# Attention value product: meta-token V layout, packed meta-probability transpose, and the accumulation in `values`

A Trainium2 kernel in Tile, reviewed for correctness before it was run.

## The reference

~~~python
import math
import jax, jax.numpy as jnp
from jax import lax
import numpy as np
D_MODEL = 1024
BATCH = 1
SEQ = 1024
DEPTH = 1
N_META = 16
HEAD_DIM = 64
N_Q_HEADS = 16
N_KV_HEADS = 4
GQA_GROUP = N_Q_HEADS // N_KV_HEADS
WINDOW = 128
SSM_WIDTH = D_MODEL
SSM_GROUP_CH = 16
SSM_GROUPS = SSM_WIDTH // SSM_GROUP_CH
SSM_STATE = 64
D_FF = -(-8 * D_MODEL // (3 * 256)) * 256
Q_W = N_Q_HEADS * HEAD_DIM
KV_W = N_KV_HEADS * HEAD_DIM
IN_COLS = Q_W + 2 * KV_W + SSM_WIDTH + 2 * D_MODEL
EPS = 1e-6
DT_MIN = 1e-3
DT_MAX = 1e-1
kernel_name = "hybrid_swa_sink_s5_gated_block"
def rmsnorm(x, g):
    xf = x.astype(jnp.float32)
    xf = xf * lax.rsqrt(jnp.mean(xf * xf, axis=-1, keepdims=True) + EPS)
    return (xf * g.astype(jnp.float32)).astype(x.dtype)
def softmax_with_sink(s, sink):
    sink = sink.astype(jnp.float32)[:, :, None, None]
    m = jnp.maximum(jnp.max(s, axis=-1, keepdims=True), sink)
    e = jnp.exp(s - m)
    return e / (jnp.sum(e, axis=-1, keepdims=True) + jnp.exp(sink - m))
def sliding_window_attention(q, k, v, sinks):
    b, L = q.shape[0], q.shape[1]
    n_blk = (L - N_META) // WINDOW
    scale = HEAD_DIM ** -0.5
    sink = sinks.reshape(N_KV_HEADS, GQA_GROUP)
    qm = q[:, :N_META].reshape(b, N_META, N_KV_HEADS, GQA_GROUP, HEAD_DIM)
    km, vm = k[:, :N_META], v[:, :N_META]
    s_m = jnp.einsum('bqkrd,bskd->bkrqs', qm, km, preferred_element_type=jnp.float32) * scale
    causal = jnp.tril(jnp.ones((N_META, N_META), dtype=bool))
    s_m = jnp.where(causal, s_m, -jnp.inf)
    p_m = softmax_with_sink(s_m, sink).astype(v.dtype)
    o_m = jnp.einsum('bkrqs,bskd->bqkrd', p_m, vm).reshape(b, N_META, Q_W)
    qb = q[:, N_META:].reshape(b, n_blk, WINDOW, N_KV_HEADS, GQA_GROUP, HEAD_DIM)
    kb = k[:, N_META:].reshape(b, n_blk, WINDOW, N_KV_HEADS, HEAD_DIM)
    vb = v[:, N_META:].reshape(b, n_blk, WINDOW, N_KV_HEADS, HEAD_DIM)
    pad = ((0, 0), (1, 0), (0, 0), (0, 0), (0, 0))
    k_prev = jnp.pad(kb[:, :-1], pad)
    v_prev = jnp.pad(vb[:, :-1], pad)
    meta_shape = (b, n_blk, N_META, N_KV_HEADS, HEAD_DIM)
    k_win = jnp.concatenate([jnp.broadcast_to(km[:, None], meta_shape), k_prev, kb], axis=2)
    v_win = jnp.concatenate([jnp.broadcast_to(vm[:, None], meta_shape), v_prev, vb], axis=2)
    s = jnp.einsum('bnqkrd,bnskd->bnkrqs', qb, k_win, preferred_element_type=jnp.float32) * scale
    qi = jnp.arange(WINDOW)[:, None]
    kj = jnp.arange(WINDOW)[None, :]
    blk = jnp.arange(n_blk)[:, None, None]
    meta_vis = jnp.ones((n_blk, WINDOW, N_META), dtype=bool)
    prev_vis = (kj > qi)[None] & (blk > 0)
    cur_vis = jnp.broadcast_to((kj <= qi)[None], (n_blk, WINDOW, WINDOW))
    mask = jnp.concatenate([meta_vis, prev_vis, cur_vis], axis=-1)
    s = jnp.where(mask[None, :, None, None], s, -jnp.inf)
    p = softmax_with_sink(s, sink).astype(v.dtype)
    o_r = jnp.einsum('bnkrqs,bnskd->bnqkrd', p, v_win).reshape(b, n_blk * WINDOW, Q_W)
    return jnp.concatenate([o_m, o_r], axis=1)
def s5_ssm(u, lam_re, lam_im, log_dt, b_re, b_im, c_re, c_im, d_skip):
    bsz, L = u.shape[0], u.shape[1]
    uf = u.astype(jnp.float32)
    ug = uf.reshape(bsz, L, SSM_GROUPS, SSM_GROUP_CH)
    dt = jnp.exp(log_dt.astype(jnp.float32))[:, None]
    lr, li = lam_re.astype(jnp.float32), lam_im.astype(jnp.float32)
    mag = jnp.exp(lr * dt)
    ar, ai = mag * jnp.cos(li * dt), mag * jnp.sin(li * dt)
    den = lr * lr + li * li
    nr, ni = ar - 1.0, ai
    fr, fi = (nr * lr + ni * li) / den, (ni * lr - nr * li) / den
    br, bi = b_re.astype(jnp.float32), b_im.astype(jnp.float32)
    bbar_re = fr[..., None] * br - fi[..., None] * bi
    bbar_im = fr[..., None] * bi + fi[..., None] * br
    xr = jnp.einsum('gpc,blgc->blgp', bbar_re, ug)
    xi = jnp.einsum('gpc,blgc->blgp', bbar_im, ug)
    a_re = jnp.broadcast_to(ar[None, None], (1, L, SSM_GROUPS, SSM_STATE))
    a_im = jnp.broadcast_to(ai[None, None], (1, L, SSM_GROUPS, SSM_STATE))
    def combine(e1, e2):
        a1r, a1i, b1r, b1i = e1
        a2r, a2i, b2r, b2i = e2
        return (a1r * a2r - a1i * a2i,
                a1r * a2i + a1i * a2r,
                a2r * b1r - a2i * b1i + b2r,
                a2r * b1i + a2i * b1r + b2i)
    _, _, sr, si = lax.associative_scan(combine, (a_re, a_im, xr, xi), axis=1)
    y = (jnp.einsum('gcp,blgp->blgc', c_re.astype(jnp.float32), sr)
         - jnp.einsum('gcp,blgp->blgc', c_im.astype(jnp.float32), si))
    y = y.reshape(bsz, L, SSM_WIDTH) + d_skip.astype(jnp.float32) * uf
    return y
def setup_inputs(seed: int = 0) -> dict:
    key = jax.random.key(seed)
    ks = jax.random.split(key, 24)
    f32 = jnp.float32
    nrm = lambda k, shape, s: jax.random.normal(k, shape, f32) * s
    gain = lambda k, shape: 1.0 + 0.02 * jax.random.normal(k, shape, f32)
    n_idx = jnp.arange(SSM_STATE, dtype=f32)
    return {
        "x": nrm(ks[0], (BATCH, SEQ, D_MODEL), 1.0),
        "meta_tokens": nrm(ks[1], (N_META, D_MODEL), 1.0),
        "norm_mix": gain(ks[2], (DEPTH, D_MODEL)),
        "w_in": nrm(ks[3], (DEPTH, D_MODEL, IN_COLS), D_MODEL ** -0.5),
        "q_norm": gain(ks[4], (DEPTH, HEAD_DIM)),
        "k_norm": gain(ks[5], (DEPTH, HEAD_DIM)),
        "attn_sinks": nrm(ks[6], (DEPTH, N_Q_HEADS), 0.5),
        "lam_re": -0.5 + nrm(ks[7], (DEPTH, SSM_GROUPS, SSM_STATE), 0.01),
        "lam_im": math.pi * n_idx + nrm(ks[8], (DEPTH, SSM_GROUPS, SSM_STATE), 0.01),
        "log_dt": jax.random.uniform(ks[9], (DEPTH, SSM_GROUPS), f32, math.log(DT_MIN), math.log(DT_MAX)),
        "ssm_b_re": nrm(ks[10], (DEPTH, SSM_GROUPS, SSM_STATE, SSM_GROUP_CH), (2 * SSM_GROUP_CH) ** -0.5),
        "ssm_b_im": nrm(ks[11], (DEPTH, SSM_GROUPS, SSM_STATE, SSM_GROUP_CH), (2 * SSM_GROUP_CH) ** -0.5),
        "ssm_c_re": nrm(ks[12], (DEPTH, SSM_GROUPS, SSM_GROUP_CH, SSM_STATE), (2 * SSM_STATE) ** -0.5),
        "ssm_c_im": nrm(ks[13], (DEPTH, SSM_GROUPS, SSM_GROUP_CH, SSM_STATE), (2 * SSM_STATE) ** -0.5),
        "ssm_d": nrm(ks[14], (DEPTH, SSM_WIDTH), 1.0),
        "w_glu": nrm(ks[15], (DEPTH, SSM_WIDTH, 2 * D_MODEL), SSM_WIDTH ** -0.5),
        "attn_branch_norm": gain(ks[16], (DEPTH, D_MODEL)),
        "ssm_branch_norm": gain(ks[17], (DEPTH, D_MODEL)),
        "w_out": nrm(ks[18], (DEPTH, D_MODEL, D_MODEL), D_MODEL ** -0.5),
        "norm_ffn": gain(ks[19], (DEPTH, D_MODEL)),
        "w_ffn_in": nrm(ks[20], (DEPTH, D_MODEL, 2 * D_FF), D_MODEL ** -0.5),
        "w_ffn_out": nrm(ks[21], (DEPTH, D_FF, D_MODEL), D_FF ** -0.5),
    }
def reference(x, meta_tokens, norm_mix, w_in, q_norm, k_norm, attn_sinks, lam_re, lam_im, log_dt,
              ssm_b_re, ssm_b_im, ssm_c_re, ssm_c_im, ssm_d, w_glu, attn_branch_norm, ssm_branch_norm,
              w_out, norm_ffn, w_ffn_in, w_ffn_out):
    b = x.shape[0]
    meta = jnp.broadcast_to(meta_tokens.astype(x.dtype)[None], (b, N_META, D_MODEL))
    h = jnp.concatenate([meta, x], axis=1)
    L = h.shape[1]
    offs = np.cumsum([Q_W, KV_W, KV_W, SSM_WIDTH, D_MODEL]).tolist()
    for i in range(DEPTH):
        xn = rmsnorm(h, norm_mix[i])
        proj = xn @ w_in[i]
        q, k, v, u, g_att, g_ssm = jnp.split(proj, offs, axis=-1)
        q = rmsnorm(q.reshape(b, L, N_Q_HEADS, HEAD_DIM), q_norm[i])
        k = rmsnorm(k.reshape(b, L, N_KV_HEADS, HEAD_DIM), k_norm[i])
        v = v.reshape(b, L, N_KV_HEADS, HEAD_DIM)
        attn = sliding_window_attention(q, k, v, attn_sinks[i])
        y = s5_ssm(u, lam_re[i], lam_im[i], log_dt[i], ssm_b_re[i], ssm_b_im[i],
                   ssm_c_re[i], ssm_c_im[i], ssm_d[i])
        z = jax.nn.gelu(y).astype(h.dtype)
        za, zb = jnp.split(z @ w_glu[i], 2, axis=-1)
        ssm = za * jax.nn.sigmoid(zb)
        merged = (jax.nn.sigmoid(g_att) * rmsnorm(attn, attn_branch_norm[i])
                  + jax.nn.sigmoid(g_ssm) * rmsnorm(ssm, ssm_branch_norm[i]))
        h = h + merged @ w_out[i]
        hn = rmsnorm(h, norm_ffn[i])
        gate, up = jnp.split(hn @ w_ffn_in[i], 2, axis=-1)
        h = h + (jax.nn.silu(gate) * up) @ w_ffn_out[i]
    return h[:, N_META:]
_drawn_inputs = setup_inputs
def setup_inputs(seed=0):
    import zlib
    import numpy as np
    out = dict(_drawn_inputs(seed))
    spreads = {}
    factors = {'norm_mix': 2.837,
     'q_norm': 6.578,
     'k_norm': 5.64,
     'attn_sinks': 8.0,
     'lam_re': 8.0,
     'ssm_b_re': 2.708,
     'ssm_b_im': 2.736,
     'ssm_c_re': 2.701,
     'ssm_c_im': 2.689,
     'attn_branch_norm': 6.016,
     'ssm_branch_norm': 5.989,
     'norm_ffn': 4.592}
    for name, (base, spread) in spreads.items():
        noise = np.random.default_rng([zlib.crc32(name.encode()), seed]).standard_normal(out[name].shape)
        drawn = base * np.exp(spread * noise) if base else spread * noise
        out[name] = __import__('jax').numpy.asarray(drawn.astype(out[name].dtype))
    for name, factor in factors.items():
        out[name] = (out[name] * factor).astype(out[name].dtype)
    return out
~~~

## The kernel before

This version passed the check below.

Parts that the change does not touch are left out, as marked.

~~~python
from contextlib import ExitStack
import concourse.bass as bass
import concourse.tile as tile
from concourse import mybir
from concourse.masks import make_identity
from concourse._compat import with_exitstack
F32 = mybir.dt.float32
F32R = mybir.dt.float32r
I32 = mybir.dt.int32
BF16 = mybir.dt.bfloat16
AF = mybir.ActivationFunctionType
ALU = mybir.AluOpType
AX = mybir.AxisListType
PSUM = bass.MemoryType.PSUM
P = 128
D = 1024
KB = D // P
NMETA = 16
T = 8
NCH = 130
HD = 64
NQ = 16
NKV = 4
GRP = 64
SSM_P = 64
DFF = 2816
NFF = DFF // P
EPS = 1e-6
NEG = -3.0e38
NPRE = 4
GAT = (22, 27, 31)
CK, CV, CU, CGA, CGS = 1024, 1280, 1536, 2560, 3584
MAGIC = 12582912.0
PI = 3.141592653589793
# ... lines 35 to 39 left out
ORDER = ("11", "12", "2", "3", "1", "22", "4")
@with_exitstack
def hybrid_layer_kernel(ctx: ExitStack, tc: tile.TileContext, x, meta_tokens, norm_mix, w_in, q_norm, k_norm,
# ... lines 43 to 47 left out
    def sbuf(name, bufs, side="left"):
        return tc.tile_pool(name=name, bufs=bufs, side=side, reuse_waits="tile")
# ... lines 50 to 52 left out
    ps = ctx.enter_context(tc.tile_pool(name="ps", bufs=1, space=PSUM))
    BANKS = {"m": 2, "s": 2, "x": 3, "q": 1}
    turn = [0]
    def bank(name, tag=None):
# ... lines 57 to 59 left out
        return ps.tile([P, 512], F32, tag=tag, bufs=BANKS[tag], name=name)
# ... lines 61 to 71 left out
    ident = const.tile([P, P], F32, name="ident")
    make_identity(nc, ident)
    ones = const.tile([P, P], F32R, name="ones")
    nc.vector.memset(ones.bitcast(F32), 1.0 / D)
    a8 = const.tile([P, 4, GRP // 2], F32, name="a8")
    a16 = const.tile([P, 4, GRP // 2], F32, name="a16")
    a32 = const.tile([P, 4, GRP // 2], F32, name="a32")
    gq = const.tile([P, 1], F32, name="gq")
    gk = const.tile([P, 1], F32, name="gk")
    nsink = const.tile([P, NQ], F32, name="nsink")
    def w_tile(src, shape, name, lo=None, pool=pool_r):
        raw = pool.tile([P, 1024], F32, tag="raw", name=f"raw_{name}")
        nc.sync.dma_start(out=raw.rearrange("p (a b) -> p a b", a=shape[0]), in_=src)
        hi = pool_w.tile([P, 1024], F32R, tag="w", name=f"wh_{name}")
        lw = pool_w.tile([P, 1024], F32R, tag="w", name=f"wl_{name}")
        nc.scalar.copy(hi, raw)
        (lo or nc.gpsimd).tensor_tensor(out=lw, in0=raw, in1=hi.bitcast(F32), op=ALU.subtract)
        return tuple(t.rearrange("p (a b) -> p a b", a=shape[0]) for t in (hi, lw))
    def w_cols(w, c0, n, name, lo=None, pools=(pool_r,)):
        per = 1024 // n
        parts = []
        for i in range(KB // per):
            src = w[i * per * P:(i + 1) * per * P, c0:c0 + n].rearrange("(a p) n -> p a n", p=P)
            parts.append(w_tile(src, (per, n), f"{name}_{i}", lo, pools[i % len(pools)]))
        return lambda kb, part: parts[kb // per][part][:, kb % per, :]
    PASSES = ((0, 0), (0, 1), (1, 0))
    def mm3(o, lhs, rhs, n):
        for kb in range(n):
            for i, (a, b) in enumerate(PASSES):
                nc.tensor.matmul(o, lhs(kb, a), rhs(kb, b),
                                 start=(kb == 0 and i == 0), stop=(kb == n - 1 and i == 2))
    def half_a(name, n=512, pool=None):
        return (pool or pool_a).tile([P, 4, n], F32R, tag="a", name=name)
    class Rows:
        def __init__(self, name, n=512):
            self.t = [half_a(f"{name}_{i}", n) for i in range(2)]
        def __getitem__(self, at):
            p, k, c = at
            if isinstance(k, int):
                return self.t[k // 4][p, k % 4, c]
            assert k.start % 4 == 0 and k.stop == k.start + 4
            return self.t[k.start // 4][p, :, c]
    def new_a(name, n=512):
        return [[Rows(f"{name}{h}{p}", n) for p in range(2)] for h in range(2)]
    def rsqrt(ms, rows, n, pool, name):
        def t(nm, dt=F32):
            return pool.tile([P, n], dt, tag=f"rs_{nm}{n}", name=f"rs_{nm}_{name}")[:rows]
# ... lines 119 to 129 left out
    def rsqrt1(ms, rows, pool, name):
        def t(nm, dt=F32):
            return pool.tile([P, 1], dt, tag=f"rs_{nm}1", name=f"rs_{nm}_{name}")[:rows]
# ... lines 133 to 142 left out
    def norm_T(src, rows, gain, emit, pool, name, bufs=2):
        ss = pool.tile([P, 1], F32, tag="ss", name=f"ss_{name}")
        xs = pool.tile([P, D], F32, tag="xs", bufs=bufs, name=f"xs_{name}")
# ... lines 146 to 149 left out
        for i in range(2):
            pt = bank(f"nt_{name}_{i}", "x")
            for k in range(4):
                nc.tensor.transpose(pt[:, k * P:k * P + rows], xs[:rows, (4 * i + k) * P:(4 * i + k + 1) * P],
                                    ident[:rows, :rows])
            emit(i, pt.rearrange("p (k n) -> p k n", k=4)[:, :, :rows])
    def split_into(dst, col, rows):
        def emit(i, pt):
            split(*(dst[p][:, 4 * i:4 * i + 4, col:col + rows] for p in range(2)), pt)
        return emit
    def split(hi, lo, src):
        nc.scalar.copy(hi, src)
        nc.vector.tensor_tensor(out=lo, in0=src, in1=hi.bitcast(F32), op=ALU.subtract)
    def step(o, v, a, g0, pool):
        n = o.shape[3]
        for k in range(2):
            m = pool.tile([P, 2, 4, NCH // 2], F32, tag="cm", name=f"cm{k}")[:, :, :, :n]
# ... lines 167 to 170 left out
            else:
                nc.vector.tensor_tensor(out=o[:, 0], in0=o[:, 0], in1=m[:, 1], op=ALU.add)
                nc.vector.tensor_tensor(out=o[:, 1], in0=o[:, 1], in1=m[:, 0], op=ALU.add)
    xn = new_a("xn", 528)
    kvp_cm = sbuf("kvp", 1, "right")
    kvp = kvp_cm.__enter__()
    ks = kvp.tile([P, 8, 256], F32, name="ks")
    v2 = kvp.tile([P, 8, NKV, 2, HD], F32R, name="v2")
    ksm = kvp.tile([NMETA, 256], F32, name="ksm")
    vm = kvp.tile([48, NKV, 2, HD], F32R, name="vm")
    po_cm = sbuf("po", 1, "right")
    po = po_cm.__enter__()
    COL = lambda b: (16 if b < 4 else 0) + (b % 4) * P
    with sbuf("p1", 2) as p1:
        g_mix = p1.tile([P, D], F32, tag="g", bufs=1, name="g_mix")
        xm = p1.tile([NMETA, D], F32, tag="xm", bufs=1, name="xm")
        xb = []
        def load(b):
            xb.append(p1.tile([P, D], F32, tag="xb", bufs=4, name=f"xb{b}"))
# ... lines 190 to 192 left out
        norm_T(xb[0], P, g_mix, split_into(xn[0], COL(0), P), p1, "x0")
        w_kv = w_cols(w_in, CK, 512, "kv", nc.vector, (pool_r, p1))
        for b in range(1, 4):
            load(b)
        nc.sync.dma_start(out=xm, in_=meta_tokens)
        for b in range(1, 8):
            if b >= 4:
                load(b)
            norm_T(xb[b], P, g_mix, split_into(xn[b // 4], COL(b), P), p1, f"x{b}")
        norm_T(xm, NMETA, g_mix, split_into(xn[0], 0, NMETA), p1, "xm")
        def xn_blk(b):
            return lambda kb, part: xn[b // 4][part][:, kb, COL(b):COL(b) + P]
        S = [P, GRP]
        smt = po.tile([P, 16, GRP], F32, tag="YC", name="smt")
# ... lines 207 to 210 left out
        lt = po.tile([GRP, 2, 2, SSM_P], F32, tag="YB", name="lt")
        dt = sm("dt")
        for i, lam in enumerate((lam_re, lam_im)):
            nc.gpsimd.dma_start(out=lt[:, i], in_=lam[0].unsqueeze(1).to_broadcast([GRP, 2, SSM_P]))
        nc.gpsimd.dma_start(out=dt, in_=log_dt[0:1, :].to_broadcast(S))
        sgn = po.tile([P, 1], F32, tag="sgn", name="sgn")
        nc.vector.memset(sgn[0:64], 1.0)
        nc.vector.memset(sgn[64:128], -1.0)
        half_pi = po.tile([P, 1], F32, tag="hp", name="half_pi")
        nc.vector.memset(half_pi, PI / 2)
        pt = bank("lamT", "x")
        for i in range(2):
            nc.tensor.transpose(pt[:, i * 64:i * 64 + 64], lt[:, i].rearrange("g a p -> g (a p)"), ident[:64, :64])
        lr, li = sm("lr"), sm("li")
        nc.vector.tensor_copy(lr, pt[:, 0:64])
        nc.vector.tensor_copy(li, pt[:, 64:128])
        kss = p1.tile([P, 9, NKV], F32, tag="kss", bufs=1, name="kss")
        nc.vector.memset(kss[:, 8], 0.0)
        def k_block(o, rows, dst, b):
            nc.scalar.copy(dst, o[:rows, 0:256])
            sq = p1.tile([P, 256], F32, tag="sq", name=f"ksq{b}")
            nc.scalar.activation(out=sq[:rows], in_=o[:rows, 0:256], func=AF.Square, scale=0.125)
            nc.vector.tensor_reduce(out=kss[:rows, b], in_=sq[:rows].rearrange("p (h d) -> p h d", d=HD),
                                    axis=AX.X, op=ALU.add)
        for b in range(8):
            o = bank(f"kv{b}")
            mm3(o, xn_blk(b), w_kv, KB)
            k_block(o, P, ks[:, b, :], b)
            split(v2[:, b, :, 0, :], v2[:, b, :, 1, :], o[:, 256:512].rearrange("p (h d) -> p h d", d=HD))
        o = bank("kvm")
        mm3(o[:NMETA], lambda kb, part: xn[0][part][:, kb, 0:NMETA], w_kv, KB)
        k_block(o, NMETA, ksm, 8)
        kr = rsqrt(kss.rearrange("p b h -> p (b h)"), P, 36, p1, "k").rearrange("p (b h) -> p b h", b=9)
        for b, (k, n) in enumerate([(ks[:, b, :], P) for b in range(8)] + [(ksm, NMETA)]):
            k = k.rearrange("p (h d) -> p h d", d=HD)
            nc.vector.tensor_tensor(out=k, in0=k, in1=kr[:n, b].unsqueeze(2).to_broadcast([n, NKV, HD]), op=ALU.mult)
        nc.vector.memset(vm.bitcast(F32), 0.0)
        split(vm[0:16, :, 0], vm[0:16, :, 1], o[:NMETA, 256:512].rearrange("p (h d) -> p h d", d=HD))
        nc.vector.tensor_copy(vm[32:48], vm[0:16])
        def tt(o, a, b, op=ALU.mult, eng=None):
            (eng or nc.vector).tensor_tensor(out=o, in0=a, in1=b, op=op)
        def ts(o, a, s1, s2=None, op0=ALU.mult, op1=None):
            if s2 is None:
                nc.vector.tensor_scalar(out=o, in0=a, scalar1=s1, scalar2=None, op0=op0)
            else:
                nc.vector.tensor_scalar(out=o, in0=a, scalar1=s1, scalar2=s2, op0=op0, op1=op1)
        def stt(o, a, s1, b, op0=ALU.mult, op1=ALU.add):
            nc.vector.scalar_tensor_tensor(out=o, in0=a, scalar=s1, in1=b, op0=op0, op1=op1)
        AR, AI, GR, GI = (po.tile([P, 8, GRP], F32, tag=n, name=n) for n in ("AR", "AI", "GR", "GI"))
        t12 = po.tile([P, 16, GRP], F32, tag="XB", name="t12")
# ... lines 261 to 293 left out
        def cmul(o, x_, y_, n):
# ... lines 295 to 298 left out
            tt(b, xi, yi)
            tt(orr, a, b, ALU.subtract)
            tt(a, xr, yi)
            tt(b, xi, yr)
# ... lines 303 to 319 left out
        tt(n_, nr, li)
        tt(fi, fi, n_, ALU.subtract)
        tt(GI[:, 7], fi, den)
        cmul((GR[:, 0:7], GI[:, 0:7]), pw(1, 8), (GR[:, 7], GI[:, 7]), 7)
# ... lines 324 to 327 left out
        for q, o in ((a8, a16), (a16, a32)):
            tt(o[:, 0], q[:, 0], q[:, 0])
            tt(o[:, 1], q[:, 2], q[:, 2])
            tt(o[:, 0], o[:, 0], o[:, 1], ALU.subtract)
            nc.vector.tensor_copy(o[:, 1], o[:, 0])
            stt(o[:, 2], q[:, 0], 2.0, q[:, 2], ALU.mult, ALU.mult)
            ts(o[:, 3], o[:, 2], -1.0)
    def xn_cols(w, c0, name, emit):
        wt = w_cols(w, c0, P, name, nc.vector)
        for h, off, n in ((0, 0, 272), (0, 272, 256), (1, 0, 512)):
            o = bank(f"{name}_{h}_{off}")
            mm3(o[:, :n], wt, lambda kb, part: xn[h][part][:, kb, off:off + n], KB)
            emit(o[:, :n], off + 528 * h, n)
    with sbuf("pp", 1) as pp:
        def u_block(f):
            uf = pp.tile([P, T, NCH], F32, tag="uf", bufs=2, name=f"uf{f}")
            def emit(o, c0, n):
                dst = uf.rearrange("p t n -> p n t")[:, c0 // T:(c0 + n) // T, :]
                src = o.rearrange("p (n t) -> p n t", t=T)
                nc.scalar.copy(dst, src)
# ... lines 348 to 350 left out
        bc = [pp.tile([P, 2, D], F32, tag="bc", bufs=2, name=f"bc{what}") for what in range(2)]
# ... lines 352 to 356 left out
        zrows = pp.tile([112, D], F32, tag="vs", bufs=2, name="zrows")
        nc.gpsimd.memset(zrows, 0.0)
        nc.gpsimd.dma_start(out=kl_d[8:15].rearrange("s c g e -> (s c) (g e)"), in_=zrows)
        AHEAD = 3
        for f in range(AHEAD):
            u_block(f)
        XB, YB, XC, YC = (po.tile([P, 16, GRP], F32, tag=n, name=n) for n in ("XB", "YB", "XC", "YC"))
        for what in range(2):
            raw = bc[what][:GRP].rearrange("g a b -> g (a b)")
            X, Y = ((XB, YB), (XC, YC))[what]
# ... lines 367 to 378 left out
        ops = [pp.tile([P, 2, D], F32, tag="bc", bufs=2, name=f"ops{i}") for i in range(2)]
        bp, cp = (ops[0][:, i].rearrange("p (g s c) -> p g s c", g=8, s=8) for i in range(2))
        tmp = ops[1][:, 0].rearrange("p (g s c) -> p g s c", g=8, s=8)
        bpts = ops[1][:, 1], pp.tile([P, D], F32, tag="bpt", name="bpt1")
        SH = [P, 8, 8, 16]
        for blk in range(8):
# ... lines 385 to 390 left out
            dd = pp.tile([P, P], F32, tag="dd", name=f"dd{blk}")
# ... lines 392 to 398 left out
            for g in range(8):
                nc.tensor.matmul(kl[:, g * 16:g * 16 + 16], bp[:, g].rearrange("p s c -> p (s c)"),
                                 XC[:, :, g0 + g], start=True, stop=True)
            for hh in range(2):
                pt = bank(f"bpT{blk}{hh}", "x")
                for g in range(4):
                    nc.tensor.transpose(pt[:, g * P:g * P + P], bp[:, hh * 4 + g].rearrange("p s c -> p (s c)"), ident)
                nc.scalar.copy(bpt[:, hh * 512:hh * 512 + 512], pt)
            kls = pp.tile([P, 8, 16], F32, tag="kls", bufs=2, name=f"kls{blk}")
            tt(kls, dd.rearrange("p (g c) -> p g c", c=16),
               ident[:, 112:128].unsqueeze(1).to_broadcast([P, 8, 16]))
            tt(kls, kls, kl[:, 0:128].rearrange("p (g c) -> p g c", c=16), ALU.add)
            nc.sync.dma_start(out=kl_d[0:8, :, g0:g0 + 8, :].rearrange("s c g e -> (s c) g e"), in_=kls)
            if blk + AHEAD < 8:
                u_block(blk + AHEAD)
            ut = pp.tile([P, 8, NCH], F32, tag="ut", bufs=2, name=f"utv{blk}")
            nc.sync.dma_start(out=ut, in_=u_d[blk].rearrange("g t c n -> (t c) g n"))
            vs = pp.tile([P, 2, 4, NCH], F32, tag="vs", bufs=2, name=f"vs{blk}")
            for e in range(2):
                for j in range(2):
                    o = bank(f"v{blk}{e}{j}", "q" if j else "x")
                    for k in range(2):
                        g = e + 4 * j + 2 * k
                        nc.tensor.matmul(o[:, k * NCH:(k + 1) * NCH], bpt[:, g * P:g * P + P], ut[:, g, :],
                                         start=True, stop=True)
                    for ri in range(2):
                        nc.scalar.copy(vs[64 * e:64 * e + 64, ri, 2 * j:2 * j + 2, :],
                                       o[64 * ri:64 * ri + 64, 0:2 * NCH].rearrange("p (k n) -> p k n", k=2))
            step(vs[:, :, :, 1::2], vs[:, :, :, 0::2], a8, 4 * blk, pp)
# ... lines 428 to 430 left out
    gates = const.tile([P, 2, KB], F32, name="gates")
    for i, g in enumerate((attn_branch_norm, ssm_branch_norm)):
        nc.sync.dma_start(out=gates[:, i, :], in_=g[0].rearrange("(f p) -> p f", p=P))
    for e in range(2):
        nc.sync.dma_start(out=gq[64 * e:64 * e + 64], in_=q_norm.rearrange("o d -> d o"))
        nc.sync.dma_start(out=gk[64 * e:64 * e + 64], in_=k_norm.rearrange("o d -> d o"))
    nc.sync.dma_start(out=nsink, in_=attn_sinks[0:1, :].to_broadcast([P, NQ]))
    nc.gpsimd.tensor_scalar(out=gq, in0=gq, scalar1=-(HD ** -0.5), scalar2=None, op0=ALU.mult)
    nc.gpsimd.tensor_scalar(out=nsink, in0=nsink, scalar1=-1.0, scalar2=None, op0=ALU.mult)
    def cols_unit(w, h, name):
        o = bank(name)
        off = OFF[h]
        mm3(o, w, lambda kb, part: cur[h][part][:, kb, off:off + 512], KB)
        return o
    cur, OFF = xn, (16, 0)
    g_w = {}
    def g_unit(i, pool, bufs):
# ... lines 448 to 452 left out
        sg = pool.tile([P, 512], F32, tag="sg", bufs=bufs, name=f"sg{which}{f}{h}")
# ... lines 454 to 457 left out
        a_ = pool.tile([P, 512], F32, tag="a", name=f"a{f}{h}")
        nc.sync.dma_start(out=a_, in_=at_d[f][:, cols])
        nc.gpsimd.tensor_tensor(out=a_, in0=a_, in1=rs_at[:, cols], op=ALU.mult)
        nc.vector.scalar_tensor_tensor(out=a_, in0=a_, scalar=gates[:, 0, f:f + 1], in1=sg,
                                       op0=ALU.mult, op1=ALU.mult)
        nc.scalar.dma_start(out=pa_d[f][:, cols], in_=a_)
    with sbuf("ag", 1, "right") as ag, sbuf("at", 2) as at:
        def one(shape, dt, name):
            return at.tile(shape, dt, tag=name, bufs=1, name=name)
        qps = [at.tile([P, 4, 256], F32, tag="qp", name=f"qp{i}") for i in range(2)]
        m_odd, m_even = one([P, 272], BF16, "m_odd"), one([P, 272], BF16, "m_even")
        for mk, p0, m0 in ((m_odd, 16, 0), (m_even, 0, 128)):
            nc.gpsimd.memset(mk, 0.0)
            nc.gpsimd.affine_select(out=mk[:, p0:p0 + P], in_=mk[:, p0:p0 + P], pattern=[[1, P]],
                                    compare_op=ALU.is_gt, fill=-NEG, base=0, channel_multiplier=-1)
            nc.gpsimd.affine_select(out=mk[:, 144:272], in_=mk[:, 144:272], pattern=[[-1, P]],
                                    compare_op=ALU.is_ge, fill=-NEG, base=0, channel_multiplier=1)
        pms = []
        def window(b):
            if b == 0:
                return 0, 144, m_even[:, 128:272], 0, None, 16
            if b % 2:
                return 272 * (b // 2), 272, m_odd, 0, 16, 144
            return 272 * (b // 2 - 1) + 144, 272, m_even, 128, 0, 144
        kt = {}
        def k_prep(kv):
            kh = at.tile([P, 4, 272], F32R, tag="kh", name=f"kh{kv}")
            kl = at.tile([P, 4, 272], F32R, tag="kl", name=f"kl{kv}")
            kt[kv] = kh.rearrange("p a b -> p (a b)"), kl.rearrange("p a b -> p (a b)")
            c0 = kv * HD
            def put(dh, dl, src):
                for e in range(2):
                    r = slice(64 * e, 64 * e + 64)
                    nc.scalar.activation(out=dh[r], in_=src, func=AF.Copy, scale=gk[0:64])
                for e in range(2):
                    r = slice(64 * e, 64 * e + 64)
                    nc.vector.scalar_tensor_tensor(out=dl[r], in0=src, scalar=gk[0:64], in1=dh[r].bitcast(F32),
                                                   op0=ALU.mult, op1=ALU.subtract)
            pt = bank(f"kTm{kv}", "x")
            nc.tensor.transpose(pt[:64, 0:NMETA], ksm[:, c0:c0 + HD], ident[:NMETA, :NMETA])
            put(kh[:, :, 0:16], kl[:, :, 0:16], pt[:64, 0:16].unsqueeze(1).to_broadcast([64, 4, 16]))
            for i in range(2):
                pt = bank(f"kT{kv}_{i}", "x")
                for k in range(4):
                    nc.tensor.transpose(pt[:64, k * P:k * P + P], ks[:, 4 * i + k, c0:c0 + HD], ident)
                put(kh[:, 2 * i:2 * i + 2, 16:], kl[:, 2 * i:2 * i + 2, 16:],
                    pt[:64].rearrange("p (a b) -> p a b", a=2))
        qw, qp, qss, qr = {}, {}, {}, {}
        def q_proj(i):
            kv, b = divmod(i, 8)
            if b == 0:
                qw[kv] = w_cols(w_in, kv * 256, 256, f"q{kv}")
            if b % 4 == 0:
                qp[i // 4] = qps.pop(0) if qps else at.tile([P, 4, 256], F32, tag="qp", name=f"qp{i}")
                qss[i // 4] = at.tile([P, 16], F32, tag="qss", name=f"qss{i}")
            o = bank(f"q{i}", "m")
            mm3(o[:, 0:256], xn_blk(b), qw[kv], KB)
            sq = at.tile([P, 256], F32, tag="qsq", bufs=1, name=f"qsq{i}")
            nc.scalar.activation(out=sq, in_=o[:, 0:256], func=AF.Square, scale=0.125)
            nc.scalar.copy(qp[i // 4][:, b % 4, :], o[:, 0:256])
            nc.vector.tensor_reduce(out=qss[i // 4][:, (b % 4) * 4:(b % 4) * 4 + 4],
                                    in_=sq.rearrange("p (h d) -> p h d", d=HD), axis=AX.X, op=ALU.add)
            if b % 4 == 3:
                qr[i // 4] = rsqrt(qss.pop(i // 4), P, 16, at, f"q{i}")
        qst, probs, pts = {}, {}, {}
        def q_turn(i):
            kv, b = divmod(i, 8)
            if b == 0:
                k_prep(kv)
            qn = at.tile([P, 256], F32, tag="qn", name=f"qn{i}")
            nc.gpsimd.tensor_tensor(out=qn.rearrange("p (h d) -> p h d", d=HD),
                                    in0=qp[i // 4][:, b % 4, :].rearrange("p (h d) -> p h d", d=HD),
                                    in1=qr[i // 4][:, (b % 4) * 4:(b % 4) * 4 + 4].unsqueeze(2)
                                    .to_broadcast([P, 4, HD]), op=ALU.mult)
            pt = bank(f"qT{i}", "q")
            for k in range(2):
                nc.tensor.transpose(pt[:, k * P:k * P + P], qn[:, k * P:k * P + P], ident)
            qs = at.tile([P, 2, 2, P], F32R, tag="qs", name=f"qs{i}")
            src = pt[:, 0:256].rearrange("p (a n) -> p a n", a=2)
# ... lines 537 to 539 left out
            for e in range(2):
                r, w = slice(64 * e, 64 * e + 64), slice(64 - 64 * e, 128 - 64 * e)
                nc.vector.scalar_tensor_tensor(out=qs[w, :, e, :], in0=src[r], scalar=gq[r],
                                               in1=qs[r, :, e, :].bitcast(F32), op0=ALU.mult, op1=ALU.subtract)
            qst[i] = qs
        def scores(i):
            kv, b = divmod(i, 8)
            qs = qst.pop(i)
            k0, n, mask, _, _, _ = window(b)
            pr = at.tile([P, 4, 272], F32, tag="pr", bufs=3, name=f"pr{i}")
            mn = at.tile([P, 4], F32, tag="mn", name=f"mn{i}")
            for h in range(4):
                o = bank(f"s{i}_{h}", "s")
                for j in range(2):
                    nc.tensor.matmul(o[:, :n], qs[:, h // 2, h % 2, :], kt[kv][j][:, k0:k0 + n],
                                     start=(j == 0), stop=(j == 1))
                nc.vector.tensor_tensor_reduce(out=pr[:, h, :n], in0=o[:, :n], in1=mask, scale=1.0,
                                               scalar=nsink[:, kv * 4 + h:kv * 4 + h + 1], op0=ALU.add, op1=ALU.min, accum_out=mn[:, h:h + 1])
            es = at.tile([P, 4], F32, tag="es", name=f"es{i}")
            den = at.tile([P, 4], F32, tag="den", name=f"den{i}")
            nc.vector.tensor_tensor(out=es, in0=mn, in1=nsink[:, kv * 4:kv * 4 + 4], op=ALU.subtract)
            for h in range(4):
                nc.scalar.activation(out=pr[:, h, :n], in_=pr[:, h, :n], func=AF.Exp, scale=-1.0,
                                     bias=mn[:, h:h + 1], accum_out=den[:, h:h + 1])
            nc.scalar.activation(out=es, in_=es, func=AF.Exp)
            nc.vector.tensor_tensor(out=den, in0=den, in1=es, op=ALU.add)
            nc.vector.reciprocal(out=den, in_=den)
            for h in range(2):
                nc.vector.tensor_scalar(out=pr[:, h, :n], in0=pr[:, h, :n], scalar1=den[:, h:h + 1], scalar2=None,
                                        op0=ALU.mult)
            nc.gpsimd.tensor_tensor(out=pr[:, 2:4, :n], in0=pr[:, 2:4, :n],
                                    in1=den[:, 2:4].unsqueeze(2).to_broadcast([P, 2, n]), op=ALU.mult)
            probs[i] = pr
        def p_turn(i):
            b = i % 8
            pr = probs.pop(i)
            _, _, _, cm, cp_, cc = window(b)
            parts = []
            for nm, col, kb in (("p", cp_, b - 1), ("c", cc, b)):
                if col is None:
                    continue
                pt = bank(f"pt{nm}{i}", "x")
                for h in range(4):
                    nc.tensor.transpose(pt[:, h * P:h * P + P], pr[:, h, col:col + P], ident)
                ph = at.tile([P, 512], F32R, tag=f"ph{nm}", name=f"ph{nm}{i}")
                pl = at.tile([P, 512], F32R, tag=f"pl{nm}", name=f"pl{nm}{i}")
                split(ph, pl, pt)
                parts.append((kb, ph, pl))
            if i < 2:
                pms.append(one([P, 4, 48], F32R, f"pm{i}"))
                nc.gpsimd.memset(pms[i].bitcast(F32), 0.0)
            pm, src = pms[i % 2], pr[:, :, cm:cm + 16]
            nc.gpsimd.tensor_copy(pm[:, :, 0:16], src)
            nc.gpsimd.tensor_tensor(out=pm[:, :, 32:48], in0=src, in1=pm[:, :, 0:16].bitcast(F32), op=ALU.subtract)
            pt = bank(f"ptm{i}", "x")
            for h in range(4):
                nc.tensor.transpose(pt[:48, h * P:h * P + P], pm[:, h, :].bitcast(F32), ident)
            pmt = at.tile([48, 512], F32R, tag="pmt", name=f"pmt{i}")
            nc.scalar.copy(pmt, pt[:48])
            pts[i] = parts, pmt
        def values(i):
            kv, b = divmod(i, 8)
            c0 = kv * HD
            parts, pm = pts.pop(i)
            o = bank(f"o{i}", "m")
            for k, (kb, ph, pl) in enumerate(parts):
                nc.tensor.matmul(o, v2[:, kb, kv].rearrange("p a d -> p (a d)"), ph, start=(k == 0), stop=False)
            for kb, ph, pl in parts:
                nc.tensor.matmul(o[:64, :], v2[:, kb, kv, 0, :], pl, start=False, stop=False)
            nc.tensor.matmul(o, vm[:, kv].rearrange("p a d -> p (a d)"), pm, start=False, stop=True)
            av = at.tile([P, 2, P], F32, tag="av", name=f"av{i}")
            ov, lv = (o[r:r + 64].rearrange("d (a e n) -> d a e n", a=2, e=2) for r in (0, 64))
            for e in range(2):
                dst = av[64 * e:64 * e + 64]
                nc.scalar.copy(dst, lv[:, :, e, :])
                nc.vector.tensor_tensor(out=dst, in0=dst, in1=ov[:, :, e, :], op=ALU.add)
            cols = slice(b * P, b * P + P)
            nc.sync.dma_start(out=at_d[2 * kv:2 * kv + 2, :, cols].rearrange("f p n -> p f n"), in_=av)
        ng = NPRE
        for i in range(ng):
# ... lines 620 to 629 left out
    def rstd_cols(acc, nb, name, pool):
        o = bank(f"ssq_{name}", "x")
        for b in range(nb):
            nc.tensor.matmul(o[:, b:b + 1], acc[:, b * P:(b + 1) * P], ones[:, 0:1].bitcast(F32),
                             start=True, stop=True)
        ms = pool.tile([P, nb], F32, tag=f"ms{nb}", name=f"ms_{name}")
        nc.vector.tensor_copy(ms, o[:, 0:nb])
        r = rsqrt(ms, P, nb, pool, name)
        rs = pool.tile([P, nb * P], F32, tag=f"rsb{nb}", name=f"rsb_{name}")
        for h in range(0, nb, 4):
            o = bank(f"rsb_{name}{h}", "x")
            for b in range(4):
                nc.tensor.matmul(o[:, b * P:(b + 1) * P], r[:, h + b:h + b + 1].to_broadcast([P, P]), ident,
                                 start=True, stop=True)
            nc.scalar.copy(rs[:, h * P:(h + 4) * P], o)
        return rs
    scan = ctx.enter_context(ExitStack())
    sp = scan.enter_context(sbuf("sp", 1))
    W = sp.tile([P, 2, GRP // 2, NCH], F32, name="W")
    nc.sync.dma_start(out=W, in_=v_d)
    gp = scan.enter_context(sbuf("gp", 2))
    with sbuf("vp", 2) as vp:
        acc = vp.tile([P, D], F32, tag="acc", bufs=1, name="acc_at")
        for f in range(KB):
            a_ = vp.tile([P, D], F32, tag="atf", name=f"atf{f}")
# ... lines 655 to 657 left out
            else:
                nc.scalar.activation(out=a_, in_=a_, func=AF.Square)
                nc.gpsimd.tensor_tensor(out=acc, in0=acc, in1=a_, op=ALU.add)
        rs_at = rstd_cols(acc, 8, "at", sp)
    m = sp.tile([P, 2, 2, GRP // 2], F32, tag="cm", name="m")
    for c in range(5, NCH - 1, 4):
# ... lines 664 to 678 left out
    for blk in range(8):
        ut = yp.tile([P, 8, NCH], F32, tag="ut", bufs=3, name=f"uty{blk}")
        nc.sync.dma_start(out=ut, in_=u_d[blk].rearrange("g t c n -> (t c) g n"))
        tp = yp.tile([P, T, P], F32, tag="tp", bufs=3, name=f"tp{blk}")
        nc.sync.dma_start(out=tp, in_=bass.AP(tensor=kl_d.tensor, offset=kl_d.offset + blk * P,
                                              ap=[[D, P], [16 * D, T], [1, P]]))
        ct = yp.tile([P, 8, P], F32, tag="ct", bufs=3, name=f"ct{blk}")
        nc.sync.dma_start(out=ct.rearrange("p g n -> p (g n)"), in_=cp_d[blk])
        ss = yp.tile([P, 4, 2, P], F32, tag="ss", name=f"ss{blk}")
        for e in range(2):
            for ri in range(2):
                cp_ = nc.vector.tensor_copy if e or ri else nc.scalar.copy
                cp_(ss[64 * ri:64 * ri + 64, :, e, :], W[64 * e:64 * e + 64, ri, 4 * blk:4 * blk + 4, 1:NCH - 1])
        z = yp.tile([P, T, P], F32, tag="z", bufs=1, name=f"z{blk}")
        for hh in range(2):
            o = bank(f"y{blk}{hh}")
            for k in range(4):
                g = 4 * hh + k
                nc.tensor.matmul(o[:, k * P:(k + 1) * P], ut[:, g, 2:], tp[:, :, g * 16:g * 16 + 16],
                                 start=True, stop=False)
                nc.tensor.matmul(o[:, k * P:(k + 1) * P], ss[:, g // 2, g % 2, :], ct[:, g, :],
                                 start=False, stop=True)
            nc.scalar.activation(
                out=z[:, :, 64 * hh:64 * hh + 64].rearrange("p t (g c) -> p g t c", c=16),
# ... lines 703 to 716 left out
    def page(name):
        return big.tile([P, D], F32, tag="s", name=name)
    with sbuf("mp", 2) as mp:
        ssm, acc = {}, {}
        def glu_unit(wa, wb, f, h):
# ... lines 722 to 726 left out
            sg = mp.tile([P, 512], F32, tag="sg", name=f"zs{f}{h}")
            nc.scalar.activation(out=sg, in_=ob, func=AF.Sigmoid)
            nc.vector.tensor_tensor(out=dst, in0=oa, in1=sg, op=ALU.mult)
            sq = mp.tile([P, 512], F32, tag="sq" if f else "acc", name=f"sq{f}{h}")
# ... lines 731 to 734 left out
            gs = mp.tile([P, 512], F32, tag="gs", name=f"gs{f}{h}")
# ... lines 736 to 738 left out
        def merge(h):
            rs = rstd_cols(acc[h], 4, f"ssm{h}", mp)
            for f in range(KB):
                src = ssm[h, f // 2][:, (f % 2) * 512:(f % 2) * 512 + 512]
                pa = mp.tile([P, 512], F32, tag="mpa", bufs=4, name=f"mpa{f}{h}")
# ... lines 744 to 761 left out
    FIRST = ("11", "12", "3")
# ... lines 763 to 770 left out
    X = {}
# ... lines 772 to 776 left out
    with sbuf("op", 2) as op_:
        g_ffn = op_.tile([P, D], F32, tag="g", bufs=1, name="g_ffn")
        nc.scalar.dma_start(out=g_ffn, in_=norm_ffn[0:1, :].to_broadcast([P, D]))
        ssq = op_.tile([P, 8, 2], F32, tag="ssq", bufs=1, name="ssq")
        h2 = [None] * 8
        def norm_h(b):
            def t(nm, dt=F32):
                return op_.tile([P, 1], dt, tag=f"r{nm}", name=f"r{nm}{b}")
# ... lines 785 to 798 left out
            for i in range(2):
                xs.append(op_.tile([P, 512], F32, tag="xs", bufs=3, name=f"xs{b}{i}"))
# ... lines 801 to 812 left out
        for n in range(2):
            w = w_cols(w_out, n * 512, 512, f"o{n}", nc.vector)
            cols = slice(512 * n, 512 * n + 512)
            for b in range(8):
                if n == 0:
                    h2[b] = page(f"h2{b}")
                elif b == 4:
                    x_part("t3", pool_a)
                    for u in range(2):
                        raw = pool_r.tile([P, 1024], F32, tag="raw", name=f"raw_e{u}")
# ... lines 823 to 825 left out
                        for i, key in enumerate(("11", "12")):
                            t = parts_of(big.tile([P, 2, 512], F32R, tag="s", name=f"we{u}{key}"))
                            split(*t, raw[:, 4 * i:4 * i + 4])
                            early[u, key] = t
                xr = op_.tile([P, 512], F32, tag="xr", name=f"xr{n}{b}")
# ... lines 831 to 839 left out
        FOR_B = {"11": "b11", "12": "b21", "2": "t2", "3": "t3", "1": "t1", "22": "t4", "4": "b22"}
# ... lines 841 to 850 left out
        def w_quarters(c0, pools, name):
            a = {}
            for i, pool in enumerate(pools):
                t = pool.tile([P, 1024], F32, tag="s" if pool is big else "raw", name=f"raw_{name}{i}")
# ... lines 855 to 861 left out
        def first_operands(u, keys, a, sums):
            for key in keys:
                if key == "3":
                    src = op_.tile([P, 512], F32, tag="xs", bufs=3, name=f"sf3_{u}").rearrange("p (k n) -> p k n", k=4)
# ... lines 866 to 870 left out
                t = parts_of(pool_w.tile([P, 2, 512], F32R, tag="w", name=f"wf{u}{key}"))
                split(*t, src)
                first_ops[u][key] = t
        def first_sums(u, a):
            t = page(f"sf{u}").rearrange("p (a k n) -> p a k n", a=2, k=4)
            s4 = op_.tile([P, 512], F32, tag="xs", bufs=3, name=f"sf4_{u}").rearrange("p (k n) -> p k n", k=4)
# ... lines 877 to 917 left out
    with sbuf("fp", 2) as fp:
        turn_w = [0]
        def operand(src, name):
            turn_w[0] += 1
            pool = fp if turn_w[0] % 3 == 0 else pool_w
            t = parts_of(pool.tile([P, 2, 512], F32R, tag="w", **({"bufs": 4} if pool is fp else {}), name=name))
            split(*t, src)
            return t
        def cell(name):
            return fp.tile([P, 512], F32, tag="c", bufs=11, name=name)
# ... lines 928 to 948 left out
        def ffn_unit(c0, u, name):
            a = w_quarters(c0, [(pool_r, fp)[u % 2]] * 2, name)
            ops = {}
            def s_(key, x_, y_, op):
                t = fp.tile([P, 512], F32, tag="sum", name=f"s{key}_{name}")
# ... lines 954 to 1006 left out
    with (sbuf("fo", 16) as fo, sbuf("rw", 2) as rw, sbuf("ra", 4) as ra, sbuf("fh", 8) as fh,
          sbuf("fs", 3) as fs):
        h2 = [fh.tile([P, D], F32, tag="h", name=f"h2o{b}") for b in range(8)]
        QUARTER = {q: (int(q[0]) - 1, int(q[1]) - 1) for q in ("11", "12", "21", "22")}
        G = 3
# ... lines 1012 to 1017 left out
        def ffn_out(j0, n, last):
            raw = {}
            def load_a(q):
                t = ra.tile([P, G, 512], F32, tag="raw", name=f"rawa{q}_{j0}")[:, :n]
                nc.sync.dma_start(out=t, in_=act_d[q][j0:j0 + n].rearrange("j p n -> p j n"))
                raw["a" + q] = t
            def load_b(i):
                t = rw.tile([P, G, D], F32, tag="raw", name=f"rawb{j0}_{i}")[:, :n]
# ... lines 1026 to 1034 left out
            def s_(key, x_, y_, op):
                t = fs.tile([P, G, 512], F32, tag="sum", name=f"{key}_{j0}")[:, :n]
                tt_(t, x_, y_, op)
                return t
            def operand(src, eng, name):
                hi, lo = (fo.tile([P, G, 512], F32R, tag="o", name=f"{name}{p}")[:, :n] for p in range(2))
# ... lines 1041 to 1043 left out
            A, B = {}, {}
# ... lines 1045 to 1057 left out
            side = {}
            def add(q, b, o, end=False):
                r, cc = QUARTER[q]
                dst = h2[b + 4 * r][:, 512 * cc:512 * cc + 512]
# ... lines 1062 to 1076 left out
_INS = ["x", "meta_tokens", "norm_mix", "w_in", "q_norm", "k_norm", "attn_sinks", "lam_re", "lam_im", "log_dt",
        "ssm_b_re", "ssm_b_im", "ssm_c_re", "ssm_c_im", "ssm_d", "w_glu", "attn_branch_norm", "ssm_branch_norm",
        "w_out", "norm_ffn", "w_ffn_in", "w_ffn_out"]
_OUTS = [((1, 1024, 1024), "float32")]
def kernel(**inputs):
# ... lines 1082 to 1088 left out
    for name in _INS:
        a = _np.ascontiguousarray(inputs[name])
        arrays[f"in_{name}_dram"] = a
        args.append(nc.dram_tensor(f"in_{name}_dram", a.shape, _mybir.dt.from_np(a.dtype), kind="ExternalInput").ap())
    for i, (shape, dtype) in enumerate(_OUTS):
        dt = _mybir.dt.from_np(_np.dtype(dtype))
        args.append(nc.dram_tensor(f"out_{i}_dram", shape, dt, kind="ExternalOutput").ap())
# ... lines 1096 to 1100 left out
~~~

## The change

The meta-token part of the attention output is repacked so that one 128x128 transpose handles all four heads of a KV group, where four 48-row transposes were needed before. The high and low halves of the probabilities sit side by side as (head, half, key) on 128 rows. A zero-padded stationary block per head, `vms[...][:, h]`, selects that head's 32 rows. The low half of the window probabilities now multiplies both halves of V, and the freed SBUF pays for the padded V tiles.

~~~diff
--- before.py
+++ after.py
@@ -176,9 +176,9 @@
     kvp = kvp_cm.__enter__()
     ks = kvp.tile([P, 8, 256], F32, name="ks")
     v2 = kvp.tile([P, 8, NKV, 2, HD], F32R, name="v2")
     ksm = kvp.tile([NMETA, 256], F32, name="ksm")
-    vm = kvp.tile([48, NKV, 2, HD], F32R, name="vm")
+    v1 = kvp.tile([32, NKV, 2, HD], F32R, name="v1")
     po_cm = sbuf("po", 1, "right")
     po = po_cm.__enter__()
     COL = lambda b: (16 if b < 4 else 0) + (b % 4) * P
     with sbuf("p1", 2) as p1:
@@ -243,11 +243,10 @@
         kr = rsqrt(kss.rearrange("p b h -> p (b h)"), P, 36, p1, "k").rearrange("p (b h) -> p b h", b=9)
         for b, (k, n) in enumerate([(ks[:, b, :], P) for b in range(8)] + [(ksm, NMETA)]):
             k = k.rearrange("p (h d) -> p h d", d=HD)
             nc.vector.tensor_tensor(out=k, in0=k, in1=kr[:n, b].unsqueeze(2).to_broadcast([n, NKV, HD]), op=ALU.mult)
-        nc.vector.memset(vm.bitcast(F32), 0.0)
-        split(vm[0:16, :, 0], vm[0:16, :, 1], o[:NMETA, 256:512].rearrange("p (h d) -> p h d", d=HD))
-        nc.vector.tensor_copy(vm[32:48], vm[0:16])
+        split(v1[0:16, :, 0], v1[0:16, :, 1], o[:NMETA, 256:512].rearrange("p (h d) -> p h d", d=HD))
+        nc.gpsimd.dma_start(out=v1[16:32], in_=v1[0:16])
         def tt(o, a, b, op=ALU.mult, eng=None):
             (eng or nc.vector).tensor_tensor(out=o, in0=a, in1=b, op=op)
         def ts(o, a, s1, s2=None, op0=ALU.mult, op1=None):
             if s2 is None:
@@ -471,21 +470,25 @@
             nc.gpsimd.affine_select(out=mk[:, p0:p0 + P], in_=mk[:, p0:p0 + P], pattern=[[1, P]],
                                     compare_op=ALU.is_gt, fill=-NEG, base=0, channel_multiplier=-1)
             nc.gpsimd.affine_select(out=mk[:, 144:272], in_=mk[:, 144:272], pattern=[[-1, P]],
                                     compare_op=ALU.is_ge, fill=-NEG, base=0, channel_multiplier=1)
-        pms = []
         def window(b):
             if b == 0:
                 return 0, 144, m_even[:, 128:272], 0, None, 16
             if b % 2:
                 return 272 * (b // 2), 272, m_odd, 0, 16, 144
             return 272 * (b // 2 - 1) + 144, 272, m_even, 128, 0, 144
+        vms = [one([P, 4, 2, HD], F32R, f"vm{i}") for i in range(2)]
+        for vm in vms:
+            nc.gpsimd.memset(vm.bitcast(F32), 0.0)
         kt = {}
         def k_prep(kv):
             kh = at.tile([P, 4, 272], F32R, tag="kh", name=f"kh{kv}")
             kl = at.tile([P, 4, 272], F32R, tag="kl", name=f"kl{kv}")
             kt[kv] = kh.rearrange("p a b -> p (a b)"), kl.rearrange("p a b -> p (a b)")
             c0 = kv * HD
+            for h in range(4):
+                nc.gpsimd.tensor_copy(vms[kv % 2][32 * h:32 * h + 32, h], v1[:, kv])
             def put(dh, dl, src):
                 for e in range(2):
                     r = slice(64 * e, 64 * e + 64)
                     nc.scalar.activation(out=dh[r], in_=src, func=AF.Copy, scale=gk[0:64])
@@ -584,30 +587,27 @@
                 ph = at.tile([P, 512], F32R, tag=f"ph{nm}", name=f"ph{nm}{i}")
                 pl = at.tile([P, 512], F32R, tag=f"pl{nm}", name=f"pl{nm}{i}")
                 split(ph, pl, pt)
                 parts.append((kb, ph, pl))
-            if i < 2:
-                pms.append(one([P, 4, 48], F32R, f"pm{i}"))
-                nc.gpsimd.memset(pms[i].bitcast(F32), 0.0)
-            pm, src = pms[i % 2], pr[:, :, cm:cm + 16]
-            nc.gpsimd.tensor_copy(pm[:, :, 0:16], src)
-            nc.gpsimd.tensor_tensor(out=pm[:, :, 32:48], in0=src, in1=pm[:, :, 0:16].bitcast(F32), op=ALU.subtract)
+            pm, src = at.tile([P, 4, 2, 16], F32R, tag="pm", bufs=1, name=f"pm{i}"), pr[:, :, cm:cm + 16]
+            nc.gpsimd.tensor_copy(pm[:, :, 0], src)
+            nc.gpsimd.tensor_tensor(out=pm[:, :, 1], in0=src, in1=pm[:, :, 0].bitcast(F32), op=ALU.subtract)
             pt = bank(f"ptm{i}", "x")
-            for h in range(4):
-                nc.tensor.transpose(pt[:48, h * P:h * P + P], pm[:, h, :].bitcast(F32), ident)
-            pmt = at.tile([48, 512], F32R, tag="pmt", name=f"pmt{i}")
-            nc.scalar.copy(pmt, pt[:48])
+            nc.tensor.transpose(pt[:, 0:P], pm.bitcast(F32).rearrange("p h a k -> p (h a k)"), ident)
+            pmt = at.tile([P, P], F32R, tag="pmt", name=f"pmt{i}")
+            nc.scalar.copy(pmt, pt[:, 0:P])
             pts[i] = parts, pmt
         def values(i):
             kv, b = divmod(i, 8)
-            c0 = kv * HD
             parts, pm = pts.pop(i)
             o = bank(f"o{i}", "m")
             for k, (kb, ph, pl) in enumerate(parts):
-                nc.tensor.matmul(o, v2[:, kb, kv].rearrange("p a d -> p (a d)"), ph, start=(k == 0), stop=False)
-            for kb, ph, pl in parts:
-                nc.tensor.matmul(o[:64, :], v2[:, kb, kv, 0, :], pl, start=False, stop=False)
-            nc.tensor.matmul(o, vm[:, kv].rearrange("p a d -> p (a d)"), pm, start=False, stop=True)
+                for j, p_ in enumerate((ph, pl)):
+                    nc.tensor.matmul(o, v2[:, kb, kv].rearrange("p a d -> p (a d)"), p_, start=(k + j == 0),
+                                     stop=(k == len(parts) - 1 and j == 1))
+            for h in range(4):
+                nc.tensor.matmul(o[:, h * P:h * P + P], vms[kv % 2][:, h].rearrange("p a d -> p (a d)"), pm, start=False,
+                                 stop=True, skip_group_check=True)
             av = at.tile([P, 2, P], F32, tag="av", name=f"av{i}")
             ov, lv = (o[r:r + 64].rearrange("d (a e n) -> d a e n", a=2, e=2) for r in (0, 64))
             for e in range(2):
                 dst = av[64 * e:64 * e + 64]
~~~

## The check

The check is the build for the chip, then a run in the instruction-level simulator with its race detector on. The run must end, and the outputs must be finite and agree with the reference within bounds. The ways it can end:

A. it passes
B. a data race: two accesses to the same memory (SBUF, PSUM or DRAM) that nothing orders, a PSUM bank conflict among them
C. a semaphore race: a wait that different increments can meet, or an increment or clear that is not ordered with a wait and can change what the wait sees
D. deadlock or hang: instructions wait on each other for ever, whether the build finds the cycle, the simulator stops, or the run times out
E. NaN or inf turns up in an output or on the way
F. wrong values: finite, but they differ from the reference by more than the check allows
G. a read of memory that was never written or still holds another tile's data, or an access out of bounds
H. the build refuses the kernel: no space, an operand or instruction that the hardware rules do not allow, or a check of the builder such as low-precision accumulation
I. the chip stops the program with an error

## The review, before the run

**PSUM accumulation in `values` (least trusted).** `o` is one full bank of 512 fp32 columns. Only the first matmul has `start=(k + j == 0)`, and it covers all 128 partitions and 512 columns, so every written-bit is set. For b = 0 there is one part and two matmuls; otherwise there are two parts and four. `stop` falls on the last of them in both cases.

The four meta matmuls then write `o[:, h * P:h * P + P]` with `start=False`. The Trainium skill's PSUM page says the stop flag has no effect on the bits and that a write without the first flag adds where the bit is set. These four therefore add. They come after the group was closed, which is what `skip_group_check=True` is for. The remaining exposure is whether the builder takes that keyword and the simulator skips the check as intended.

**Index mapping.** `pm` is [P, 4, 2, 16], flattened as "p (h a k)", so the transposed row is 32h + 16a + k. `vms[kv % 2][32 * h:32 * h + 32, h]` holds `v1[:, kv]`, whose row 16a + k is meta key k in both halves of V. Other rows of that slot are zero. Head h thus gets the sum over a and k of p[h,a,k]·V[k], in columns h·128 onward, matching the `ph` layout. The final sum of `ov` and `lv` is unchanged.

**Initialisation.**
- `v1[0:16]` is filled by `split` in both halves for all four KV heads. Rows 16 to 31 come from the DMA.
- `vms` is zeroed over all 128 partitions before the copies.
- `pm[:, :, 0]` and `pm[:, :, 1]` together fill `pm`, and `pmt` is written in full. No stale or NaN row meets a zero weight.

**Partition rules.** Row 16 is not a quadrant start, and it is reached by DMA rather than by an engine. Engine copies start at 0, 32, 64 and 96 with 32 partitions each. `nc.gpsimd.tensor_copy` here moves data from quadrant 0 to quadrant h. The GPSIMD page's warning about reading partitions that another core wrote presupposes Pool operations that move between partitions. `v1` is not written by a Pool compute instruction, so that hazard does not arise on its read.

**DMA dtype.** `nc.gpsimd.dma_start(out=v1[16:32], in_=v1[0:16])` has a float32r destination, which the DMA page counts as a cast allowed only from GpSimd. That is the queue used. The values are already rounded, so a cast leaves them unchanged.

**Ordering and reuse.**
- `vms[kv % 2]` is rewritten 16 turns later, and Tile tracks the earlier matmul reads. `k_prep(1)` writes the other tile while the last values of kv 0 may be pending.
- `pm` has `bufs=1`. Its only readers are the subtract and the transpose of the same `p_turn`, so the next trip waits on earlier work only and no cycle forms.
- `pmt` keeps two slots and the same span from `p_turn` to `values`.
- `v1` lives in `kvp` beside `ks` and `v2`, which attention also reads.

**Space.** Bytes per partition in `at`: before, 2·768 for `pm0` and `pm1` plus 2·2048 for `pmt`, which is 5632. After, 2·2048 for `vms`, 512 for `pm` and 2·512 for `pmt`, which is again 5632. `v1` takes the 2048 that `vm` took.

**float32r operands.** Zeroing through `bitcast(F32)` was already done for `vm`, which fed a matmul. Pool already writes float32r matmul operands in `w_tile`.

**Numerics.** `pl` now multiplies both halves of V, adding the low-by-low term in rows 64 to 127. This can only improve accuracy. Products with the zero rows are exact zeros, because the probabilities are finite.

**Names.** `c0` is no longer needed in `values`, and `pms` is gone from every shown use.

Chances: A 86%, B 2%, C 1%, D 2%, E 1%, F 2%, G 1%, H 4%, I 1%.

Forecast: A

## The result

The version passed the check. It also gave the right result on a Trainium2 chip.

## Which parts matter

Each of these was run through the same check:

- the change without its part at lines 602 to 609 (from `c0 = kv * HD`) of the kernel before: was refused by the build ("AssertionError: matmul output free dimension mismatch: expected 128 (rhs free dimension), but got 512 /   line 1096, in kernel: hybrid_layer_kernel(tc, *args) /   line 624, in hybrid_layer_kernel: f(i + ahead)")

## Why

The version passed the check and was right on a Trainium2 chip. The slips below were not run, except the one marked as run.

**Accumulating into `o`.** Only the first window matmul starts the bank: `start=(k + j == 0)` holds for k = 0, j = 0 alone, whether there is one part (b = 0) or two. That matmul covers all 128 partitions and 512 columns. The Trainium skill's PSUM page says that a later matmul without the first flag adds where the bit is set, and that the stop flag changes nothing. The four meta matmuls write `o[:, h * P:h * P + P]` with `start=False`, so they add after the window group has ended. With `start=(j == 0)`, the second part would restart the bank and lose the first part. With a start on each head's matmul, every slice would keep only its meta term. By the PSUM rule both would give finite wrong values; whether a check of the builder would refuse either first was not tried.

**Row mapping.** `pm.bitcast(F32).rearrange("p h a k -> p (h a k)")` puts head h, half a, key k on row 32h + 16a + k after the transpose. `vms[kv % 2][32 * h:32 * h + 32, h]` receives `v1[:, kv]`, whose rows 16a + k hold key k for either a. All other rows of slot h must be zero, since the other heads' probabilities lie there. `nc.gpsimd.memset(vm.bitcast(F32), 0.0)` supplies those zeros once. Every `k_prep` overwrites the same four diagonal blocks, so the zeros last. Without the memset the matmul would read rows of the tile that nothing had written.

**Two `vms` tiles.** `k_prep(kv)` writes `vms[kv % 2]` and `values` reads the same index. A tile is rewritten for kv + 2, 16 turns after kv. Tile keeps the order in which the code traces these accesses, so each `values` of kv must be traced before `k_prep(kv + 2)`. The loop that sets the skew is left out above; the passing values show that the skew fits. If q_turn runs ahead of `values` across a KV boundary, a single tile would give the last turns of one kv the next one's V, finite and without a race.

**`v1`.** `split` fills rows 0 to 15, and `nc.gpsimd.dma_start(out=v1[16:32], in_=v1[0:16])` fills the rest. The DMA page allows a casting transfer from GpSimd only and counts any float32r destination as a cast, so the queue matters.

**Space and reuse.** In `at`, two `vms`, one `pm` and two `pmt` take 5632 bytes per partition, the same as the old `pm0`, `pm1` and two `pmt`. `pm` with `bufs=1` has its last reader, the transpose, in the same `p_turn`. The next trip's copy waits only on earlier work.

**The part left out (run).** With the old body of `values`, the build refused: "matmul output free dimension mismatch: expected 128 (rhs free dimension), but got 512". `pm` is now 128 columns wide, and the old meta matmul paired it with all 512 columns of `o`. The name `vm` still resolved there, as the variable left by `for vm in vms`, so the width check caught the mismatch. This shows that the packed transpose and the per-head matmuls must change together.

**Not settled.** No run shows whether `skip_group_check=True` is needed, whether an engine copy to row 16 would be refused, or what the added low-by-low term of the window part does to the error.

## On a chip

The chip run gave the right result. One such run does not prove the order between the Pool memset of `vms` and the Pool copies into other partitions: the GPSIMD page says consecutive Pool instructions are no barrier between its cores. In this code that order rests on the waits Tile adds, which nothing shown prints.

## The review in hindsight

The forecast was right. The step that decided it was the count of `start` over one and two parts, joined to the rule that a matmul without it adds where the bit is set. The row formula 32h + 16a + k and the byte sum 5632 closed the layout and space questions with numbers.

Two closures were thinner than they read. "Tile tracks the earlier matmul reads" protects `vms[kv % 2]` only if every `values` of kv is traced before `k_prep(kv + 2)`. That depends on the skew of a loop left out above, and the review could have marked it as open. On Pool, the review closed the read of `v1` but not the write over `vms`, where a memset is followed by copies on the same engine into other partitions.

"This can only improve accuracy" rests on the added term being part of the exact product and was not measured; the passing run shows only that the error stayed within bounds.

## What to carry to other kernels

When several small products are packed into one operand with zero-padded selector blocks, write out the row formula on both sides, and check that the padding is zeroed and that later rewrites touch only the selected blocks. When a matmul adds into column slices of a bank that another matmul started, check that the start, or a matmul after it, covered every partition and column added to and that no matmul starts the bank again on those partitions before the add. When a tile changes shape, follow every use of it: in the run with the part left out, an old name still resolved, and it was a width check that refused the stale matmul.
